# A change to a kernel

A Trainium2 kernel in Tile for eight cores. Each change is traced through the code before it is run; then its result is given, and at the end why.

## The inputs

From the reference program:

~~~python
D_MODEL = 1024
BATCH = 1
SEQ = 256
DEPTH = 2
CTX_LEN = 256
GRID_W = 64
D_MIX = D_MODEL
RET_DIM = D_MIX // 2
DIFF_DIM = D_MIX - RET_DIM
RET_HEADS = 4
RET_HEAD_DIM = RET_DIM // RET_HEADS
DIFF_HEADS = 4
DIFF_V_HEAD = DIFF_DIM // DIFF_HEADS
DIFF_QK_HEAD = DIFF_V_HEAD // 2
D_PROJ = 4 * RET_DIM + 3 * DIFF_DIM
PROJ_SPLITS = [RET_DIM, 2 * RET_DIM, 3 * RET_DIM, 4 * RET_DIM, 4 * RET_DIM + DIFF_DIM, 4 * RET_DIM + 2 * DIFF_DIM]
CHUNK = 128
Q_BLOCK = 128
D_FF = 2816
N_EXPERTS = 8
TOP_K = 2
N_DENSE = (DEPTH + 1) // 2
N_MOE = DEPTH // 2
ROPE_BASE = 10000.0
EPS = 1e-6
kernel_name = "hymba_retnet_diffattn_moe_prefix_block"
~~~

The reference program's inputs, by name, type and shape, before any split over the cores:

~~~text
x: bfloat16 [1, 256, 1024]
c: bfloat16 [1, 1024]
ctx: bfloat16 [1, 256, 1024]
c_ctx: bfloat16 [1024]
ada_w: bfloat16 [2, 1024, 6144]
ada_b: bfloat16 [2, 6144]
norm1_g: bfloat16 [2, 1024]
norm2_g: bfloat16 [2, 1024]
w_in: bfloat16 [2, 1024, 3584]
ret_decay_fwd: bfloat16 [2, 4]
ret_decay_bwd: bfloat16 [2, 4]
ret_gn_g: bfloat16 [2, 512]
diff_qn_g: bfloat16 [2, 64]
diff_kn_g: bfloat16 [2, 64]
lam_q1: bfloat16 [2, 64]
lam_k1: bfloat16 [2, 64]
lam_q2: bfloat16 [2, 64]
lam_k2: bfloat16 [2, 64]
diff_subln_g: bfloat16 [2, 128]
w_out: bfloat16 [2, 1024, 1024]
ffn_w_gate: bfloat16 [1, 1024, 2816]
ffn_w_up: bfloat16 [1, 1024, 2816]
ffn_w_down: bfloat16 [1, 2816, 1024]
router_w: bfloat16 [1, 1024, 8]
router_b: bfloat16 [1, 8]
moe_w_gate: bfloat16 [1, 8, 1024, 2816]
moe_w_up: bfloat16 [1, 8, 1024, 2816]
moe_w_down: bfloat16 [1, 8, 2816, 1024]
~~~

## The kernel

This version passes the check below. Parts that the changes do not touch are left out, as marked.

~~~python
import math
import ml_dtypes
import numpy as np
import concourse.bass as bass
import concourse.tile as tile
from concourse import mybir
BF = mybir.dt.bfloat16
F16 = mybir.dt.float16
F32 = mybir.dt.float32
I32 = mybir.dt.int32
AF = mybir.ActivationFunctionType
OP = mybir.AluOpType
AX = mybir.AxisListType
GROUPS = [list(range(8))]
EPS = 1e-6
C0 = 128
CX = 64
FB = ((0, 128), (128, 128), (256, 96))
NFE = 22
def input_shard_spec():
    c8 = ("core_a", "core_b", "hbm")
    c4 = ("core_a", "core_b")
# ... lines 23 to 35 left out
def _tables():
# ... lines 37 to 40 left out
    def rope(t):
        ang = np.concatenate([(t // 64)[:, None] * inv, (t % 64)[:, None] * inv], 1)
        ang = np.concatenate([ang] * 4, 1).T
        return np.cos(ang), np.sin(ang)
    rt = np.zeros((128, 128))
    for m in range(128):
        if m % 64 < 32:
            rt[m + 32, m] = -1.0
        else:
            rt[m - 32, m] = 1.0
    j = np.broadcast_to(np.arange(256.0), (128, 256))
# ... lines 52 to 66 left out
def kernel(tc: tile.TileContext, ins: dict, outs: list) -> None:
    nc = tc.nc
    ve, sc, gp, te, sy = nc.vector, nc.scalar, nc.gpsimd, nc.tensor, nc.sync
    tb_f32, tb_core, tb_f16, tb_bf = _tables()
    d_f32 = nc.inline_tensor(tb_f32, name="tab_f32")
# ... lines 72 to 78 left out
    with ExitStack() as st:
# ... lines 80 to 82 left out
        ps = st.enter_context(tc.psum_pool(name="ps", bufs=8))
        big = st.enter_context(tc.sbuf_pool(name="big", bufs=1))
        class Region:
            def __init__(self, lo, hi):
                self.lo, self.hi, self.at = lo, hi, lo
            def tile(self, shape, dt, name):
                n = math.prod(shape[1:]) * mybir.dt.size(dt)
                n = -(-n // 32) * 32
                assert self.at + n <= self.hi, (name, self.at, n, self.hi)
                t = big.tile(list(shape), dt, name=name, offset=self.at)
                self.at += n
                return t
        RB = 45056
        r_wg, r_wu, r_wd = (lambda: Region(0, RB)), (lambda: Region(RB, 2 * RB)), (lambda: Region(2 * RB, 3 * RB))
        S_LO, S_MID, S_HI = 3 * RB, 3 * RB + 27648, 3 * RB + 27648 + 14336
        reg_g, reg_u, reg_d = r_wg(), r_wu(), r_wd()
        s_hi0 = Region(S_MID, S_HI)
        def psum(name, dt=F32):
            return ps.tile([128, 2048 // mybir.dt.size(dt)], dt, name=name, tag="ps")
        def warm(n, behind, N=128):
            w = psum("warm")
            for i in range(n):
                m = te.matmul(w[:, :N], identb[:], identb[:, :N], start=True, stop=True)
                tc.add_manual_dep(m.ins, behind.ins.name, NOSYNC, reason="warm")
                behind = m
        def bc(ap, shape):
            return ap.to_broadcast(shape)
        epsc = cst.tile([128, 1], F32, name="epsc")
        ve.memset(epsc[:], EPS)
        LNEXP, SILU = "natural_log_exp_and_others", "silu_and_others"
        loaded, users = [None], []
        NOSYNC = mybir.DependencyInfo(mybir.DependencyClass.NoSync, mybir.DependencyReason.DATA)
        def table(name):
            t = sc.preload_act_table_set(name)
            for u in users:
                tc.add_manual_dep(t.ins, u, NOSYNC, reason="table")
            users.clear()
            loaded[0] = t.ins.name
        def actv(*a, **k):
            i = sc.activation(*a, **k)
            tc.add_manual_dep(i.ins, loaded[0], NOSYNC, reason="table")
            users.append(i.ins.name)
            return i
        table(LNEXP)
        def rsqrt(out, in_, scale=1.0):
            actv(out, in_, AF.Ln, bias=epsc[: out.shape[0]], scale=scale)
            return actv(out, out, AF.Exp, scale=-0.5)
        def silu_exp(out, x, t, behind=None):
            i = actv(t, x, AF.Exp, scale=-1.0)
            if behind is not None:
                tc.add_manual_dep(i.ins, behind.ins.name, NOSYNC, reason="late")
            gp.tensor_scalar(t, t, 1e30, None, OP.min)
            actv(t, t, AF.Ln, bias=1.0)
            actv(t, t, AF.Exp, scale=-1.0)
            ve.tensor_tensor(out, t, x, OP.mult)
        SYNC = mybir.DependencyInfo(mybir.DependencyClass.Sync, mybir.DependencyReason.DATA)
        loads = {}
        def after(anchor, *starts):
            loads.setdefault(anchor, []).extend(starts)
        def reached(anchor, inst):
            for s in loads.pop(anchor, []):
                tc.add_manual_dep(s().ins, inst.ins.name, SYNC, reason=anchor)
        ada0 = reg_u.tile([128, 8, 768], BF, "ada0")
        xn = reg_u.tile([128, 8, 512], F32, "xn")
        u_mark = reg_u.at
        xrow = reg_u.tile([128, 4, 1024], BF, "xrow")
        identb = cst.tile([128, 128], BF, name="identb")
# ... lines 150 to 153 left out
        sel12 = cst.tile([128, 24], BF, name="sel12")
        rowa = cst.tile([28, 128], BF, name="rowa")
        rowb = cst.tile([32, 128], BF, name="rowb")
        rowc = cst.tile([8, 128], BF, name="rowc")
# ... lines 158 to 160 left out
        adaw = [ada0, reg_g.tile([128, 8, 768], BF, "ada1")]
        def load_ada(l, k):
            return sy.dma_start(
                out=adaw[l][:, k : k + 2, :],
                in_=ins["ada_w"][l, 128 * k : 128 * k + 256, :].rearrange("(k p) f -> p k f", p=128),
            )
# ... lines 167 to 169 left out
        for l in range(2):
            reg = (reg_g, reg_d)[l]
            win.append(reg.tile([128, 8, 7, 128], BF, f"win{l}"))
            wout.append(reg.tile([128, 8, 1024], BF, f"wout{l}"))
        def load_win(l, k):
            v = ins["w_in"][l].rearrange("(k p) (g h c) -> h k p g c", p=128, g=7, h=4)
            return sy.dma_start(out=win[l][:, k], in_=v[bass.ds(head, 1), k].rearrange("o p g c -> (o p) g c"))
        def load_win_part(k, g):
            v = ins["w_in"][0].rearrange("(k p) (g h c) -> h g p k c", p=128, g=7, h=4)
            src = v[bass.ds(head, 1), g, :, k : k + 4].rearrange("o p k c -> (o p) k c")
            return sy.dma_start(out=win[0][:, k : k + 4, g], in_=src)
        for i, n in ((0, "norm1_g"), (16, "norm2_g")):
            sy.dma_start(out=rowb[i : i + 16, :], in_=ins[n][:, :].rearrange("l (k p) -> (l k) p", p=128))
        for g in (5, 4, 1, 0):
            load_win_part(0, g)
        dec = cst.tile([128, 4], BF, name="dec")
        pcc = cst.tile([128, 784], F32, name="pcc")
        f32c = cst.tile([128, 896], F32, name="f32c")
        f32n = s_hi0.tile([128, 512], F32, "f32n")
        f16c = cst.tile([128, 512], F16, name="f16c")
        ident, blk64, tri, ones16 = (f16c[:, 128 * i : 128 * i + 128] for i in range(4))
        rtmp = Region(S_LO, S_MID)
        lamv = cst.tile([128, 4, 2, 64], BF, name="lamv")
        def load_decay(i, n):
            return sy.dma_start(out=dec[:, i : i + 2], in_=ins[n][:, :].rearrange("l o -> (l o)").partition_broadcast(128))
        def load_row(i, n, c, w):
            return sy.dma_start(out=rowc[i : i + 2, c : c + w], in_=ins[n][:, :])
        def load_lam(i, n):
            return sy.dma_start(out=lamv[:, i, :, :], in_=ins[n][:, :].partition_broadcast(128))
# ... lines 199 to 217 left out
        rbt = cst.tile([128, 8], BF, name="rbt")
        rwt = cst.tile([128, 8, 8], BF, name="rwt")
        def load_wout(l, k):
            return sy.dma_start(
                out=wout[l][:, k : k + 2],
                in_=ins["w_out"][l, 128 * k : 128 * k + 256, :].rearrange("(k p) f -> p k f", p=128),
            )
        d_mark = reg_d.at
        wfg = reg_d.tile([128, 8, 352], BF, "wfg")
        wfu = reg_d.tile([128, 8, 352], BF, "wfu")
        wfd = s_hi0.tile([128, 3, 1024], BF, "wfd")
        def load_ffn(dst, n, k):
            return sy.dma_start(out=dst[:, k : k + 4], in_=ins[n][0, 128 * k : 128 * k + 512, :].rearrange("(k p) f -> p k f", p=128))
        def load_wfd(i):
            f0, fn = FB[i]
            return sy.dma_start(out=wfd[:fn, i, :], in_=ins["ffn_w_down"][0, f0 : f0 + fn, :])
        def load_router():
            sy.dma_start(out=rbt[:], in_=ins["router_b"][0, :].partition_broadcast(128))
            return sy.dma_start(out=rwt[:], in_=ins["router_w"][0].rearrange("(k p) e -> p k e", p=128))
        ru, rg_, rd = r_wu(), r_wg(), r_wd()
        NP = NFE // 2
        wu, wg, wd = [None] * NP, [None] * NP, [None] * NP
        def load_gu(dst, reg, n, f):
            dst[f] = reg.tile([128, 8, 256], BF, f"{n}{f}")
            return sy.dma_start(out=dst[f][:], in_=ins[n][0, 0, :, 256 * f : 256 * f + 256].rearrange("(k p) f -> p k f", p=128))
        def load_wd(f):
            wd[f] = rd.tile([128, 2, 1024], BF, f"wd{f}")
            return sy.dma_start(out=wd[f][:], in_=ins["moe_w_down"][0, 0, 256 * f : 256 * f + 256, :].rearrange("(f p) d -> p f d", p=128))
# ... lines 246 to 266 left out
        def gather(src, shape, dt, name, reg=None):
            sh = [shape[0], 8] + list(shape[1:])
            dst = reg.tile(sh, dt, name) if reg else act.tile(sh, dt, name=name)
            with tc.collective(replica_groups=GROUPS, shared_outs=[dst[:]], sems=1) as cc:
                cc.remote_dma_broadcast_einops(dst[:], src[:], remote_sem=cc.sems[0], repeat="R p f -> S p R f")
                cc.wait_inc(cc.sems[0], 16, acquire=[dst[:]])
            return dst
        def gather_h(srcs, nx, name, regs, pieces):
            dst = [reg.tile([128, 8 * nx, 8, 32], F16, f"{name}{n}") for n, reg in enumerate(regs)]
            flat = []
            for d, src, n in zip(dst, srcs, pieces):
                m = 8 * nx // n
                flat += [(d[:, m * i : m * i + m], src.rearrange("p (a j) -> p a j", j=32)[:, m * i : m * i + m]) for i in range(n)]
            with tc.collective(replica_groups=GROUPS, shared_outs=[d[:] for d in dst], sems=len(flat)) as cc:
                for i, (d, src) in enumerate(flat):
                    cc.remote_dma_broadcast_einops(d, src, remote_sem=cc.sems[i], repeat="R p a j -> S p a R j")
                for i, (d, _) in enumerate(flat):
                    cc.wait_inc(cc.sems[i], 16, acquire=[d])
            return [lambda k, d=d: d[:, nx * k : nx * k + nx].rearrange("p x S j -> p (x S j)") for d in dst]
        def gather_t(src, name, reg):
            dst = reg.tile([128, 8, 8, 32], F16, name)
            sv = src.rearrange("p (a j) -> p a j", j=32)
            with tc.collective(replica_groups=GROUPS, shared_outs=[dst[:]], sems=2) as cc:
                for i in range(2):
                    cc.remote_dma_broadcast_einops(
                        dst[:, 4 * i : 4 * i + 4], sv[:, 4 * i : 4 * i + 4], remote_sem=cc.sems[i], repeat="R p a j -> S p a R j"
                    )
                for i in range(2):
                    cc.wait_inc(cc.sems[i], 16, acquire=[dst[:, 4 * i : 4 * i + 4]])
            return dst[:].rearrange("p k S j -> p k (S j)")
        def alltoall(src, F, name, reg=None, dst=None):
            dst = dst or (reg.tile([128, 8, F], F16, name) if reg else act.tile([128, 8, F], F16, name=name))
            with tc.collective(replica_groups=GROUPS, shared_outs=[dst[:]], sems=1) as cc:
                cc.remote_dma_broadcast_einops(dst[:], src[:], remote_sem=cc.sems[0], rearrange="R p S f -> S p R f")
                cc.wait_inc(cc.sems[0], 16, acquire=[dst[:]])
            return dst
        def ada(l, behind=None):
            mp = psum(f"mp{l}")
            for k in range(8):
                for i in range(6):
                    m = te.matmul(mp[:, 2 * i : 2 * i + 2], adaw[l][:, k, 128 * i : 128 * i + 128], silc[:, k, :], start=(k == i == 0), stop=False)
                    if k == i == 0 and behind:
                        tc.add_manual_dep(m.ins, behind, NOSYNC, reason="late")
            mine = cst.tile([128, 12], F32, name=f"modmine{l}")
            te.matmul(mp[:, 0:12], rowa[:12, :], sel12[:12, 12 * l : 12 * l + 12], start=False, stop=True)
            i = sc.copy(mine[:], mp[:, 0:12])
            reached(f"mod{l}", i)
            return mine
        def ada_gather(l, mine):
            full = gather(mine, [128, 12], F32, f"mod{l}")
            modt[l] = full[:].rearrange("p r (i v) -> p (r i) v", v=2)
        def mod(l, j):
            return modt[l][:, 8 * j : 8 * j + 8, :]
        ab = {}
        def make_ab(l):
            for n, (g, js, jc) in enumerate(((g1[l], 0, 1), (g2[l], 3, 4))):
                a = cst.tile([128, 8, 2], F32, name=f"A{l}{n}")
                i = ve.scalar_tensor_tensor(a[:], mod(l, jc), 1.0, bc(g.unsqueeze(2), [128, 8, 2]), OP.add, OP.mult)
                if n == 0:
                    ab[l, "inst"] = i
                ab[l, n] = (a, mod(l, js))
        order = {}
        def pin(inst):
            e = inst.ins.engine
            if e in order:
                tc.add_manual_dep(inst.ins, order[e], NOSYNC, reason="order")
            order[e] = inst.ins.name
            return inst
        onesb = cst.tile([128, 128], BF, name="onesb")
        ve.memset(onesb[:], 1.0 / 1024)
        one1 = rtmp.tile([128, 128], F32, "one1")
        gp.memset(one1[:], 1.0)
        identf = cst.tile([128, 128], F32, name="identf")
# ... lines 340 to 343 left out
        xsq = rtmp.tile([128, 4], F32, "xsq")
        xr_ = rtmp.tile([128, 4], F32, "xr_")
        dg = rtmp.tile([128, 4, 128], F32, "dg")
        rstx = rtmp.tile([128, 512], F32, "rstx")
        junks = [rtmp.tile([128, 1024], BF, f"junkx{b}") for b in range(2)]
# ... lines 349 to 351 left out
        cola = cst.tile([128, 28], F32, name="cola")
        th = cst.tile([128, 16], F32, name="th")
        silc = cst.tile([128, 8, 2], F16, name="silc")
        def squares(x):
            b = 2 * x
            pin(actv(junks[0][:], xrow[:, b], AF.Square, accum_out=xsq[:, b : b + 1]))
            pin(ve.scalar_tensor_tensor(junks[1][:], xrow[:, b + 1], 1.0, xrow[:, b + 1], OP.mult, OP.mult, accum_out=xsq[:, b + 1 : b + 2]))
        def transposes(x):
            for i in range(2):
                for k in range(4):
                    for b in range(2):
                        pin(te.transpose(
                            xps[x][i][:, 256 * k + 128 * b : 256 * k + 128 * b + 128],
                            xrow[:, 2 * x + b, 128 * (4 * i + k) : 128 * (4 * i + k) + 128],
                            identb[:],
                        ))
        def factors(x):
            bs = slice(2 * x, 2 * x + 2)
            pin(actv(xr_[:, bs], xsq[:, bs], AF.Ln, bias=epsc[:], scale=1.0 / 1024))
            pin(actv(xr_[:, bs], xr_[:, bs], AF.Exp, scale=-0.5))
        def diagonals(x):
            for b in range(2):
                pin(ve.tensor_scalar(dg[:, 2 * x + b], identf[:], xr_[:, 2 * x + b : 2 * x + b + 1], None, OP.mult))
        def spread_factors(x):
            for b in range(2):
                pin(te.matmul(rxp[x][:, 128 * b : 128 * b + 128], one1[:], dg[:, 2 * x + b], start=True, stop=True))
            pin(sc.copy(rstx[:, 256 * x : 256 * x + 256], rxp[x][:, 0:256]))
        def normed(x, i):
            v = xps[x][i][:].rearrange("p (k f) -> p k f", k=4)
            xs = slice(256 * x, 256 * x + 256)
            pin(ve.tensor_tensor(xn[:, 4 * i : 4 * i + 4, xs], v, bc(rstx[:, xs].unsqueeze(1), [128, 4, 256]), OP.mult))
# ... lines 383 to 405 left out
        spread_factors(1)
        mine0 = ada(0, order[mybir.EngineType.PE])
        normed(1, 0)
        normed(1, 1)
        ada_gather(0, mine0)
        xres = act.tile([128, 8, 2, 32], F32, name="xres")
        tpb = psum("tpb", BF)
        warm(30, te.transpose(tpb[:, 0:32], rowb[:], identb[:32, :32]))
        cols = cst.tile([128, 32], F32, name="cols")
        sc.copy(cols[:], tpb[:, 0:32])
        g1 = [cols[:, 8 * l : 8 * l + 8] for l in range(2)]
        g2 = [cols[:, 16 + 8 * l : 24 + 8 * l] for l in range(2)]
        make_ab(0)
        behind = ab[0, "inst"].ins.name
        def late(inst):
            tc.add_manual_dep(inst.ins, behind, NOSYNC, reason="late")
        reg_u.at = u_mark
        h0 = reg_u.tile([128, 8, 512], F16, "h0")
        h0lo = reg_u.tile([128, 8, 512], F16, "h0lo")
        A, B = ab[0, 0]
        h32 = [rtmp.tile([128, 512], F32, f"h32{i}") for i in range(3)]
        def hi_part(k, x):
            xs = slice(256 * x, 256 * x + 256)
            if k % 2 and x:
                pin(ve.tensor_scalar(h0[:, k, xs], xn[:, k, xs], A[:, k, x : x + 1], B[:, k, x : x + 1], OP.mult, OP.add))
            else:
                pin(actv(h0[:, k, xs], xn[:, k, xs], AF.Identity, scale=A[:, k, x : x + 1], bias=B[:, k, x : x + 1]))
        def lo_part(k):
            t = h32[k % 3]
            for x in range(2):
                xs = slice(256 * x, 256 * x + 256)
                pin(ve.tensor_scalar(t[:, xs], xn[:, k, xs], A[:, k, x : x + 1], B[:, k, x : x + 1], OP.mult, OP.add))
            i = gp.tensor_tensor(h0lo[:, k], t[:], h0[:, k], OP.subtract) if k % 2 else pin(ve.tensor_tensor(h0lo[:, k], t[:], h0[:, k], OP.subtract))
            return i.ins.name
        done_lo = 0
# ... lines 441 to 449 left out
        def pool_late(inst):
            tc.add_manual_dep(inst.ins, pool_free, NOSYNC, reason="late")
# ... lines 452 to 458 left out
        lnt = cst.tile([128, 4], F32, name="lnt")
        lg = cst.tile([128, 4], F32, name="lg")
        absd = cst.tile([128, 4], F32, name="absd")
# ... lines 462 to 464 left out
        mn = cst.tile([128, 4], F32, name="mn")
# ... lines 466 to 468 left out
        lgb = cst.tile([128, 4], F32, name="lgb")
        ve.tensor_scalar(lgb[:], lg[:], 256.0, lnks, OP.mult, OP.add)
        nlg = cst.tile([128, 4], F32, name="nlg")
        ve.tensor_scalar(nlg[:], lg[:], -1.0, None, OP.mult)
        kscol = cst.tile([128, 1], F32, name="kscol")
        ve.memset(kscol[:], lnks)
        dtab = [cst.tile([128, 4, 128], F32, name=f"D{l}") for l in range(2)]
        def make_dtab(l, behind):
            D = dtab[l]
# ... lines 478 to 486 left out
            for i in acts:
                tc.add_manual_dep(i.ins, behind, NOSYNC, reason="late")
# ... lines 489 to 492 left out
        nlam = [cst.tile([128, 1], F32, name=f"nlam{l}") for l in range(2)]
        lam_i = [0.8 - 0.6 * float(np.exp(-0.3 * l)) for l in range(2)]
        def make_lam(pin):
            lp = cst.tile([128, 4, 64], F32, name="lp")
            pin(ve.tensor_tensor(lp[:, 0:2], lamv[:, 0], lamv[:, 1], OP.mult))
            pin(ve.tensor_tensor(lp[:, 2:4], lamv[:, 2], lamv[:, 3], OP.mult))
            ls = cst.tile([128, 4], F32, name="ls")
            pin(ve.tensor_reduce(ls[:], lp[:], AX.X, OP.add))
            pin(actv(ls[:], ls[:], AF.Exp))
            for l in range(2):
                ve.scalar_tensor_tensor(nlam[l][:], ls[:, 2 + l : 3 + l], -lam_i[l], ls[:, l : l + 1], OP.add, OP.subtract)
        sclc = cst.tile([128, 8], F32, name="sclc")
        marks = {}
        def make_ropes(behind):
            tpc = psum("tpc", BF)
            i = te.transpose(tpc[:, 0:8], rowc[:], identb[:8, :8])
            marks["tpc"] = i.ins.name
            tc.add_manual_dep(i.ins, behind.ins.name, NOSYNC, reason="late")
            colc = cst.tile([128, 8], F32, name="colc")
            late(ve.tensor_copy(colc[:], tpc[:, 0:8]))
            late(ve.tensor_copy(sclc[:, 0:2], colc[:, 0:2]))
            for l in range(2):
                late(ve.tensor_scalar(sclc[:, 2 + l : 3 + l], colc[:, 2 + l : 3 + l], 1.0 - lam_i[l], None, OP.mult))
            late(ve.tensor_scalar(sclc[:, 4:6], colc[:, 4:6], 0.125, None, OP.mult))
            late(ve.tensor_copy(sclc[:, 6:8], colc[:, 6:8]))
        dtmp = [s_hi0.tile([128, 2, 128], F32, f"dtmp{i}") for i in range(5)]
        make_dtab(0, behind)
        def mixer(l, hk, hlok, hkb, hq, hloq):
            nx = 2 if l == 0 else 1
            nq = 128 * nx
            W = win[l]
            reg = Region(S_LO, S_MID)
            cosk, sink = rope_k[l]
            def mw(shape, dt, name):
                return reg.tile(shape, dt, name + str(l))
# ... lines 528 to 534 left out
            qf = mw([128, 128], F32, "qf")
            room = Region(RB, RB + 28672) if l == 0 else Region(S_LO, reg.at)
            rsk = [mw([128, 512], F32, f"rsk{c}") for c in range(2)]
            rsq = mw([128, 4], F32, "rsq")
            def lw(shape, dt, name):
                return room.tile(shape, dt, name + str(l))
# ... lines 541 to 549 left out
            rq16 = mw([128, 256], F16, "rq16")
            sc.copy(rk16[:], rkp[:])
            sc.copy(rq16[:, :nq], rqp[:, :nq])
            gth = mw([128, 256], F32, "gth")
            sg = mw([128, 256], F32, "sg")
# ... lines 555 to 557 left out
            for k in range(8):
                i = te.matmul(dkp[:], W[:, k, 5], hlok(k), start=False, stop=(k == 7))
                if k == 4 and l == 0:
                    tc.add_manual_dep(i.ins, marks["tpc"], NOSYNC, reason="late")
                te.matmul(dqp[:, :nq], W[:, k, 4], hloq(k), start=False, stop=(k == 7))
            gps = psum("gps")
            for k in range(8):
                i = te.matmul(gps[:, :nq], W[:, k, 3], hq(k), start=(k == 0), stop=(k == 7))
            order = {mybir.EngineType.PE: i.ins.name}
            def pin(inst):
                e = inst.ins.engine
                if e in order:
                    tc.add_manual_dep(inst.ins, order[e], NOSYNC, reason="order")
                order[e] = inst.ins.name
                return inst
            def mm(*a, **k):
                return pin(te.matmul(*a, **k))
            def act_(*a, **k):
                return pin(actv(*a, **k))
            def rsqrt_(out, in_, scale=1.0):
                act_(out, in_, AF.Ln, bias=epsc[:], scale=scale)
                return act_(out, out, AF.Exp, scale=-0.5)
            def keep(n):
                w = psum("warm")
                for _ in range(n):
                    mm(w[:, 0:128], identb[:], identb[:], start=True, stop=True)
# ... lines 584 to 587 left out
            def v_block(b):
                vps[b] = psum("vp")
                for k in range(8):
                    mm(vps[b][:, 0:256], hkb(k, b), W[:, k, 2:7:4, :], start=(k == 0), stop=(k == 7))
            def v_copy(b):
                act_(vr[:, b], vps[b][:, 0:128], AF.Identity, accum_out=vs[:, b : b + 1])
                pin(sc.copy(v16[:, b, 128:256], vps[b][:, 128:256]))
            def v_center(b, n):
                bs = slice(b, b + n)
                pin(ve.scalar_tensor_tensor(v16[:, bs, 0:128], bc(vs[:, bs].unsqueeze(2), [128, n, 128]), -1.0 / 128, vr[:, bs], OP.mult, OP.add))
# ... lines 598 to 632 left out
            act_(rsk[0][:], msk[0][:], AF.Ln, bias=epsc[:], scale=1.0 / 64)
            khi_done = pin(sc.copy(khi[:, 0:256], kf[:]))
            pin(sc.copy(qhi[:, 0:128], qf[:]))
            act_(rsk[0][:], rsk[0][:], AF.Exp, scale=-0.5)
            v_block(1)
# ... lines 638 to 645 left out
            send = act.tile([128, 8, 32 * nx], F16, name=f"mixs{l}")
# ... lines 647 to 650 left out
            nks = [128 * nb for nb in nbs]
            p16 = [(lw if l == 0 else mw)([128, 2, 512], F16, f"p16{x}") for x in xs]
            s32 = [[(lw if l == 0 else mw)([128, nks[x]], F32, f"s32{x}{c}") for c in range(2)] for x in xs]
            stat = mw([128, 16], F32, "stat")
            sums, mx, nmx, rc = (stat[:, 4 * i : 4 * i + 4] for i in range(4))
            sp = {}
            def scores(x):
                q = slice(128 * x, 128 * x + 128)
                sp[x] = [psum("sp"), psum("sp")]
                for qa, ka in ((qhi, khi), (qlo, khi), (qhi, klo)):
                    for c in range(2):
                        pp = slice(64 * c, 64 * c + 64)
                        mm(sp[x][c][:, : nks[x]], qa[pp, q], ka[pp, kks[x]], start=(qa is qhi and ka is khi), stop=(ka is klo))
            def softmax(x):
                for c in range(2):
                    j = 2 * x + c
                    col = lambda t: t[:, j : j + 1]
                    pin(ve.tensor_tensor_reduce(s32[x][c][:], sp[x][c][:, : nks[x]], rsk[c][:, kks[x]], 1.0, -3.0e38, OP.mult, OP.max, col(mx)))
                    pin(ve.tensor_scalar(col(nmx), col(mx), -1.0, col(rsq), OP.mult, OP.mult))
                    act_(p16[x][:, c, : nks[x]], s32[x][c][:], AF.Exp, scale=col(rsq), bias=col(nmx), accum_out=col(sums))
            dg = [[lw([128, 128], F16, f"dg{x}{c}") for c in range(2)] for x in xs]
            def shares(x):
                for c in range(2):
                    j = 2 * x + c
                    pin(ve.reciprocal(rc[:, j : j + 1], sums[:, j : j + 1]))
                    if c:
                        pin(ve.tensor_scalar(dg[x][c][:], ident, rc[:, j : j + 1], nlam[l][:], OP.mult, OP.mult))
                    else:
                        pin(ve.tensor_scalar(dg[x][c][:], ident, rc[:, j : j + 1], None, OP.mult))
            rs, sd, at, ob = {}, {}, {}, {}
            def ret_scores(x):
                rs[x] = psum("rs")
                for b in range(nbs[x]):
                    t = 128 * (k0s[x] + b)
                    mm(rs[x][:, 128 * b : 128 * b + 128], rk16[:, t : t + 128], rq16[:, 128 * x : 128 * x + 128], start=True, stop=True)
            def decays(x):
                nb = nbs[x]
                sd[x] = lw([128, nb, 128], F16, f"sd{x}")
                pin(ve.tensor_tensor(sd[x][:], rs[x][:, : nks[x]].rearrange("p (b q) -> p b q", q=128), dtab[l][:, 0:nb], OP.mult))
            def weights(x):
                at[x] = lw([128, nks[x]], F16, f"atb{x}")
                banks = [psum("at") for _ in range(nbs[x] // 2)]
                for c in range(2):
                    for b in range(nbs[x]):
                        mm(
                            banks[b // 2][:, 128 * (b % 2) : 128 * (b % 2) + 128],
                            p16[x][:, c, 128 * b : 128 * b + 128],
                            dg[x][c][:],
                            start=(c == b % 2 == 0),
                            stop=(c == b % 2 == 1),
                        )
                for i, p in enumerate(banks):
                    pin((sc.copy if i else ve.tensor_copy)(at[x][:, 256 * i : 256 * i + 256], p[:, 0:256]))
            def attended(t, x):
                if t not in ob:
                    ob[t] = psum(f"ob{t}")
                nb = nbs[x]
                for b in range(nb):
                    w = at[x][:, 128 * b : 128 * b + 128] if t else sd[x][:, b]
                    mm(ob[t][:, 128 * x : 128 * x + 128], v16[:, k0s[x] + b, 128 * t : 128 * t + 128], w, start=(b == 0), stop=(b == nb - 1))
            zt, rt_, ss = {}, {}, {}
            def out_z(t):
                zt[t] = lw([128, nq], F32, f"z{t}")
                if t:
                    pin(ve.tensor_scalar(zt[t][:], ob[t][:, :nq], sclc[:, 2 + l : 3 + l], None, OP.mult))
                else:
                    pin(ve.scalar_tensor_tensor(zt[t][:], ob[t][:, :nq], sclc[:, l : l + 1], sg[:, :nq], OP.mult, OP.mult))
            def out_sq(t):
                s2 = lw([128, nq], BF, f"s2{t}")
                act_(s2[:], ob[t][:, :nq], AF.Square)
                ss[t] = psum("oss")
                mm(ss[t][:, :nq], onesb[:], s2[:], start=True, stop=True)
            def out_send(t):
                split = lambda ap: ap.rearrange("p (x S i) -> p x S i", x=nx, S=8)
                i = pin(ve.tensor_tensor(sv[:, t], split(zt[t][:]), split(rt_[t][:]), OP.mult))
                if t:
                    reached(f"mix{l}", i)
# ... lines 728 to 737 left out
            v_block(3)
            keep(24 if nx == 2 else 16)
            v_copy(2)
            v_copy(3)
# ... lines 742 to 761 left out
            out_sq(1)
            keep(30 if nx == 2 else 24)
            pin(ve.tensor_tensor(sg[:, :nq], gth[:, :nq], gps[:, :nq], OP.mult))
            out_z(0)
            out_z(1)
            for t in range(2):
                rt_[t] = lw([128, nq], F32, f"r{t}")
                act_(rt_[t][:], ss[t][:, :nq], AF.Ln, bias=epsc[:], scale=8.0)
            for t in range(2):
                khi_done = act_(rt_[t][:], rt_[t][:], AF.Exp, scale=-0.5)
                out_send(t)
            if l == 0:
                make_dtab(1, khi_done.ins.name)
            recv = alltoall(send, 32 * nx, f"mixr{l}")
            ops = [psum("op0"), psum("op1")]
            nt = 32 * nx
            for d in range(8):
                for c in range(8):
                    t, h = divmod(c, 4)
                    i = te.matmul(
                        ops[d // 4][:, nt * (d % 4) : nt * (d % 4) + nt],
                        wout[l][:, c, 128 * d : 128 * d + 128],
                        recv[:, 2 * h : 2 * h + 2, 16 * nx * t : 16 * nx * (t + 1)].rearrange("p s (x i) -> p x s i", x=nx),
                        start=(c == 0),
                        stop=(c == 7),
                    )
            done = i
            def update(ks):
                o = ops[ks.start // 4][:, 0 : 4 * nt].rearrange("p (k x j) -> p k x j", k=4, x=nx)
                tmp = wk.tile([128, 4, nx, 32], F32, name=f"tmpo{l}")
                ve.tensor_tensor(tmp[:], o, bc(mod(l, 2)[:, ks, 0:nx].unsqueeze(3), [128, 4, nx, 32]), OP.mult)
                xr = xres[:, ks, 0:nx]
                return ve.tensor_tensor(xr, xr, tmp[:], OP.add)
            return update, done
        def norm_own(l, n, nx, update, lo=False):
            A, B = ab[l, n]
            T = 32 * nx
            sq = wk.tile([128, 8, 64], BF, name="sqo")
            h = wk.tile([128, 8, 2, 32], F32, name="hown")
            r = wk.tile([128, 64], F32, name="rown")
            o = wk.tile([128, 512], F16, name="own16")[:, : 8 * T]
            o2 = wk.tile([128, 512], F16, name="own16lo")[:, : 8 * T]
            sp = psum("ssq")
            hf = h[:].rearrange("p k x i -> p k (x i)")
            halves = (slice(0, 4), slice(4, 8))
            last = None
            def pin(inst):
                nonlocal last
                if last is not None:
                    tc.add_manual_dep(inst.ins, last, NOSYNC, reason="order")
                last = inst.ins.name
                return inst
            for ks in halves:
                pin(update(ks))
                actv(sq[:, ks, :T].rearrange("p k (x i) -> p k x i", x=nx), xres[:, ks, 0:nx, :], AF.Square)
            for k in range(8):
                i = te.matmul(sp[:, :T], onesb[:], sq[:, k, :T], start=(k == 0), stop=(k == 7))
            for ks in halves:
                pin(ve.tensor_tensor(h[:, ks, 0:nx], xres[:, ks, 0:nx, :], bc(A[:, ks, 0:nx].unsqueeze(3), [128, 4, nx, 32]), OP.mult))
            rsqrt(r[:, :T], sp[:, :T])
            ov, o2v = (t.rearrange("p (k x i) -> p k x i", k=8, x=nx) for t in (o, o2))
            m = 2 if nx == 2 else 4
            for k in range(0, 8, m):
                ks = slice(k, k + m)
                pin(ve.tensor_tensor(hf[:, ks, :T], hf[:, ks, :T], bc(r[:, :T].unsqueeze(1), [128, m, T]), OP.mult))
                Bb = bc(B[:, ks, 0:nx].unsqueeze(3), [128, m, nx, 32])
                e = pin(ve.tensor_tensor(ov[:, ks], h[:, ks, 0:nx], Bb, OP.add))
            if nx == 1:
                reached("h3", e)
            if lo:
                for ks in halves:
                    Bb = bc(B[:, ks, 0:nx].unsqueeze(3), [128, 4, nx, 32])
                    pin(ve.tensor_tensor(h[:, ks, 0:nx], h[:, ks, 0:nx], Bb, OP.add))
                    pin(ve.tensor_tensor(o2v[:, ks], h[:, ks, 0:nx], ov[:, ks], OP.subtract))
            return o, o2, i
        def xq(src):
            return lambda k: src[:, k].rearrange("p (x t) -> p x t", x=2)[:, :, bass.ds(half * 128, 128)]
        update, done = mixer(0, lambda k: h0[:, k], lambda k: h0lo[:, k], lambda k, b: h0[:, k, 128 * b : 128 * b + 128], xq(h0), xq(h0lo))
        mine1 = ada(1, done.ins.name)
        h2, _, done = norm_own(0, 1, 2, update)
        warm(30, done)
        table(SILU)
        reg = Region(S_LO, S_MID)
        (h2a,) = gather_h([h2], 2, "h2all", [reg], (4,))
        ada_gather(1, mine1)
        a16 = reg.tile([128, 3, 512], F16, "affn")
        slf0 = None
        for f, (f0, fn) in enumerate(FB):
            gpm, upm = psum("gpm"), psum("upm")
            for k in range(8):
                for w, pt in ((wfg, gpm), (wfu, upm)):
                    i = te.matmul(pt[:fn, :], w[:, k, f0 : f0 + fn], h2a(k), start=(k == 0), stop=(k == 7))
                    if f == k == 0 and w is wfg:
                        reached("h2", i)
            sl = reg.tile([128, 512], F16, f"slf{f}") if f < 2 else slf0
            slf0 = sl if f == 0 else slf0
            actv(sl[:fn], gpm[:fn, :], AF.Silu)
            ve.tensor_tensor(a16[:fn, f], sl[:fn], upm[:fn, :], OP.mult)
        rreg = Region(S_LO, S_MID)
        yr = [rreg.tile([128, 8, 256], F16, f"yrecv{c}") for c in range(2)]
        with tc.collective(replica_groups=GROUPS, shared_outs=[t[:] for t in yr], sems=2) as cc:
            for c in range(2):
                ys = reg.tile([128, 8, 256], F16, f"ysend{c}")
                for d in range(4):
                    D = 4 * c + d
                    yp = psum("yp")
                    for f, (f0, fn) in enumerate(FB):
                        i = te.matmul(yp[:], wfd[:fn, f, 128 * D : 128 * D + 128], a16[:fn, f], start=(f == 0), stop=(f == 2))
                    for x in range(2):
                        dst = ys[:, :, 64 * d + 32 * x : 64 * d + 32 * x + 32]
                        src = yp[:, 256 * x : 256 * x + 256].rearrange("p (S j) -> p S j", S=8)
                        gate = mod(0, 5)[:, D, x : x + 1]
                        if x:
                            last = ve.tensor_scalar(dst, src, gate, None, OP.mult)
                        else:
                            actv(dst, src, AF.Identity, scale=gate)
                reached(f"y{c}", last)
                cc.remote_dma_broadcast_einops(yr[c][:], ys[:], remote_sem=cc.sems[c], rearrange="R p S f -> S p R f")
                cc.wait_inc(cc.sems[c], 16, acquire=[yr[c][:]])
        table(LNEXP)
        make_ab(1)
        warm(40, i)
        yps = [psum("ysum0"), psum("ysum1")]
        def update(ks):
            c = ks.start // 4
            for r in range(8):
                te.matmul(yps[c][:, 0:256], ident, yr[c][:, r], start=(r == 0), stop=(r == 7))
            xr = xres[:, ks]
            return ve.tensor_tensor(xr, xr, yps[c][:, 0:256].rearrange("p (k x i) -> p k x i", k=4, x=2), OP.add)
        h1, h1lo, done = norm_own(1, 0, 2, update, lo=True)
        warm(40, done)
        s_hi1 = Region(S_MID, S_HI)
        reg_d.at = d_mark
        h1a, h1l = gather_h([h1, h1lo], 2, "h1all", [reg_d, s_hi1], (4, 2))
        def sq_(src):
            return lambda k: src(k)[:, 0:256].rearrange("p (S j) -> p S j", S=8)[:, :, bass.ds(half * 16, 16)]
        update, done = mixer(1, h1a, h1l, lambda k, b: h1a(k)[:, 128 * b : 128 * b + 128], sq_(h1a), sq_(h1l))
        h3, _, done = norm_own(1, 1, 1, update)
        h3_done = done
        warm(30, done)
        table(SILU)
        reg = Region(S_LO, S_MID)
        h3a = gather_t(h3, "h3all", reg)
        lgp = psum("lgp")
        lt = act.tile([128, 2, 8], F32, name="lt")
        for b in range(2):
            for k in range(8):
                i = te.matmul(lgp[:, 8 * b : 8 * b + 8], h3a[:, k, 128 * b : 128 * b + 128], rwt[:, k, :], start=(k == 0), stop=(k == 7))
        htok = reg.tile([128, 2, 1024], F16, "htok")
        for b in range(2):
            for c in range(2):
                hp = psum("hp", F16)
                for k in range(4):
                    te.transpose(hp[:, 128 * k : 128 * k + 128], h3a[:, 4 * c + k, 128 * b : 128 * b + 128], ident)
                sc.copy(htok[:, b, 512 * c : 512 * c + 512], hp[:, 0:512])
        ve.tensor_tensor(lt[:], lgp[:, 0:16].rearrange("p (b e) -> p b e", b=2), bc(rbt[:].unsqueeze(1), [128, 2, 8]), OP.add)
        mx8 = act.tile([128, 2, 8], F32, name="mx8")
        for b in range(2):
            ve.max(mx8[:, b], lt[:, b])
        v1, v2 = mx8[:, :, 0], mx8[:, :, 1]
        le = lt[:, :, bass.ds(pid, 1)].rearrange("p b o -> p (b o)")
        sel16 = act.tile([128, 2], F16, name="sel16")
        ve.tensor_tensor(sel16[:], le, v2, OP.is_ge)
        pop = psum("pop")
        te.matmul(pop[:, 0:1], tri, sel16[:, 0:1], start=True, stop=True)
        te.matmul(pop[:, 1:2], tri, sel16[:, 1:2], start=True, stop=False)
        te.matmul(pop[:, 1:2], ones16, sel16[:, 0:1], start=False, stop=True)
        te.matmul(pop[:, 2:3], ones16, sel16[:, 0:1], start=True, stop=False)
        te.matmul(pop[:, 2:3], ones16, sel16[:, 1:2], start=False, stop=True)
        pos = act.tile([128, 3], F32, name="pos")
        ve.tensor_copy(pos[:], pop[:, 0:3])
        cnt = act.tile([128, 1], I32, name="cnt")
        ve.tensor_copy(cnt[:], pos[:, 2:3])
        sel = act.tile([128, 2], F32, name="sel")
        ve.tensor_copy(sel[:], sel16[:])
        ed = act.tile([128, 2], F32, name="ed")
        gate = act.tile([128, 2], F32, name="gate")
        ve.tensor_tensor(ed[:], v1, v2, OP.add)
        ve.scalar_tensor_tensor(ed[:], ed[:], -0.5, le, OP.mult, OP.add)
        actv(ed[:], ed[:], AF.Tanh)
        ve.tensor_scalar(ed[:], ed[:], 0.5, 0.5, OP.mult, OP.add)
        ve.tensor_tensor(gate[:], ed[:], sel[:], OP.mult)
        zs = [reg.tile([128, 8, 128], F16, f"zsend{c}") for c in range(2)]
        n = C0
        oreg = Region(S_MID, S_HI)
        zr = [oreg.tile([128, 8, 128], F16, f"zrecv{c}") for c in range(2)]
        P, Pg = (reg.tile([128, 2, n], F16, nm) for nm in ("P", "Pg"))
        sla, slb = (reg.tile([128, n], F32, nm) for nm in ("sla", "slb"))
        ae = reg.tile([128, NFE, n], F16, "ae")
        y16 = reg.tile([128, 1024], F16, "ye")
        hs = reg.tile([128, 8, n], F16, "hs")
        pgt = reg.tile([128, 256], F16, "pgt")
        zacc = oreg.tile([128, 8, 256], F16, "zacc")
        aex = oreg.tile([128, NFE, CX], F16, "aex")
        hsx = oreg.tile([128, 8, CX], F16, "hsx")
        yxt = reg.tile([128, 8, CX], F16, "yxt")
        yx = reg.tile([CX, 1024], F16, "yx")
        pgx = oreg.tile([CX, 256], F16, "pgx")
        posx = act.tile([128, 2], F32, name="posx")
        i = gp.memset(zacc[:], 0.0)
        tc.add_manual_dep(i.ins, h3_done.ins.name, NOSYNC, reason="late")
        def one_hot(dst, n, at, weight):
            for b in range(2):
                ve.tensor_scalar(dst[:, b, :n], jrow[:, 0:n], at[:, b : b + 1], weight[:, b : b + 1], OP.is_equal, OP.mult)
        def rows_in(dst, n, at):
            one_hot(P, n, at, sel)
            m = 512 // n
            for k4 in range(0, 8, m):
                hsp = psum("hsp")
                for k in range(k4, k4 + m):
                    for b in range(2):
                        te.matmul(hsp[:, n * (k - k4) : n * (k - k4) + n], htok[:, b, 128 * k : 128 * k + 128], P[:, b, :n], start=(b == 0), stop=(b == 1))
                (ve.tensor_copy if k4 else sc.copy)(dst[:, k4 : k4 + m], hsp[:].rearrange("p (k n) -> p k n", k=m))
        def gate_up(dst, src, n):
            for f in range(NFE):
                eg, eu = psum("eg"), psum("eu")
                for w, pt in ((wg, eg), (wu, eu)):
                    for k in range(8):
                        te.matmul(pt[:, :n], w[f // 2][:, k, 128 * (f % 2) : 128 * (f % 2) + 128], src[:, k], start=(k == 0), stop=(k == 7))
                s_ = (sla, slb)[f % 2]
                actv(s_[:, :n], eg[:, :n], AF.Silu)
                ve.tensor_tensor(dst[:, f], s_[:, :n], eu[:, :n], OP.mult)
        def gates(dst, n, at):
            one_hot(Pg, n, at, gate)
            ptp = psum("ptp", F16)
            for b in range(2):
                te.transpose(ptp[:n, 128 * b : 128 * b + 128], Pg[:, b, :n], ident)
            ve.tensor_copy(dst[:n], ptp[:n, 0:256])
        def down_half(c, yp, fs):
            for f in fs:
                i = te.matmul(yp[:n], ae[:, f], wd[f // 2][:, f % 2, 512 * c : 512 * c + 512], start=(f == 0), stop=(f == NFE - 1))
            return i
        def down_copy(c, yp):
            ve.tensor_copy(y16[:n, 512 * c : 512 * c + 256], yp[:n, 0:256])
            sc.copy(y16[:n, 512 * c + 256 : 512 * c + 512], yp[:n, 256:512])
        def extra_rows():
            rows_in(hsx, CX, posx)
            gate_up(aex, hsx, CX)
            gates(pgx, CX, posx)
            ve.tensor_scalar(posx[:], posx[:], float(-CX), None, OP.add)
            yp = psum("yxp")
            for d in range(8):
                for f in range(NFE):
                    te.matmul(yp[:, CX * d : CX * d + CX], wd[f // 2][:, f % 2, 128 * d : 128 * d + 128], aex[:, f], start=(f == 0), stop=(f == NFE - 1))
            sc.copy(yxt[:], yp[:].rearrange("p (d n) -> p d n", d=8))
            yt = psum("yxt", F16)
            for d in range(8):
                te.transpose(yt[:CX, 128 * d : 128 * d + 128], yxt[:, d], ident)
            ve.tensor_copy(yx[:], yt[:CX, :])
            for d in range(0, 8, 2):
                zp = psum("zxp")
                for e in range(2):
                    te.matmul(zp[:, 256 * e : 256 * e + 256], yx[:, 128 * (d + e) : 128 * (d + e) + 128], pgx[:], start=True, stop=True)
                ve.tensor_tensor(zacc[:, d : d + 2], zacc[:, d : d + 2], zp[:].rearrange("p (d t) -> p d t", d=2), OP.add)
        rows_in(hs, n, pos)
        ve.tensor_scalar(posx[:], pos[:, 0:2], float(-C0), None, OP.add)
        gate_up(ae, hs, n)
        gates(pgt, n, pos)
        yp = [psum("yep0"), psum("yep1")]
        down_half(0, yp[0], range(NFE))
        engines = [mybir.EngineType.PE, mybir.EngineType.Activation, mybir.EngineType.DVE, mybir.EngineType.Pool, mybir.EngineType.SP]
        nrows = nc.values_load(cnt[0:1, 0:1], engines=engines, min_val=0, max_val=256)
        with tc.If(nrows > C0):
            with tc.For_i(C0, nrows, CX):
                extra_rows()
        NF0 = 3
        reg = r_wg()
        x4 = reg.tile([128, 8, 32], BF, "x4")
        orow = [reg.tile([32, 512], BF, f"orow{c}") for c in range(2)]
        oall = [reg.tile([32, 8, 512], BF, f"oall{c}") for c in range(2)]
        ov = outs[0][0].rearrange("(s S i) d -> s i S d", s=2, S=8)
        def finish(c):
            ks = slice(4 * c, 4 * c + 4)
            sp = psum("zsum")
            for r in range(8):
                te.matmul(sp[:, 0:128], ident, zr[c][:, r], start=(r == 0), stop=(r == 7))
            ve.tensor_tensor(x4[:, ks], sp[:, 0:128].rearrange("p (k i) -> p k i", i=32), xres[:, ks, 0, :], OP.add)
            tp = psum("tpo", BF)
            for k in range(4):
                te.transpose(tp[:32, 128 * k : 128 * k + 128], x4[:, 4 * c + k, :], identb[:])
            (ve.tensor_copy if c else sc.copy)(orow[c][:], tp[:32, 0:512])
        def store(c):
            for s in range(2):
                sy.dma_start(out=ov[s][:, :, 512 * c : 512 * c + 512], in_=oall[c][16 * s : 16 * s + 16])
        with tc.collective(replica_groups=GROUPS, shared_outs=[t[:] for t in (*zr, *oall)], sems=4) as cc:
            def send(c):
                cc.remote_dma_broadcast_einops(zr[c][:], zs[c][:], remote_sem=cc.sems[c], rearrange="R p S f -> S p R f")
            def spread(c):
                cc.remote_dma_broadcast_einops(oall[c][:], orow[c][:], remote_sem=cc.sems[2 + c], repeat="R p f -> S p R f")
            def wait(i):
                cc.wait_inc(cc.sems[i], 16, acquire=[(*zr, *oall)[i][:]])
            for c in range(2):
                if c:
                    down_half(1, yp[1], range(NF0, NFE))
                down_copy(c, yp[c])
                zps = [psum("zp") for _ in range(4)]
                for d, zp in enumerate(zps):
                    m = te.matmul(zp[:, 0:256], ident, zacc[:, 4 * c + d], start=True, stop=False)
                if c == 0:
                    m = down_half(1, yp[1], range(NF0))
                for d, zp in enumerate(zps):
                    D = 4 * c + d
                    i = te.matmul(zp[:, 0:256], y16[:n, 128 * D : 128 * D + 128], pgt[:n], start=False, stop=True)
                    tc.add_manual_dep(i.ins, m.ins.name, NOSYNC, reason="order")
                    dst = zs[c][:, :, 32 * d : 32 * d + 32]
                    src = zp[:, 0:256].rearrange("p (S t) -> p S t", S=8)
                    g5 = mod(1, 5)[:, D, 0:1]
                    if d % 2:
                        ve.tensor_scalar(dst, src, g5, None, OP.mult)
                    else:
                        actv(dst, src, AF.Identity, scale=g5)
                send(c)
                if c == 0:
                    wait(0)
            finish(0)
            spread(0)
            wait(1)
            finish(1)
            spread(1)
            wait(2)
            wait(3)
        for c in range(2):
            store(c)
~~~

## The check

Each version is built for the chip and then run in the instruction-level simulator with its race detector on. The run must end, and the outputs must be finite and agree with the reference within bounds. A version can fail by a data race, a semaphore race, a deadlock, NaN or inf, wrong values, a read of memory that it has not written, or a refusal by the build. The simulator fills memory that was never written with NaN and refuses most reads of bytes that still belong to an earlier tile. Tile gives a tile its slot at its first write; tiles of one tag take their slots in the order in which the code first writes them, while other ready work may be reordered; a deadlock over slots is found when the kernel is built.

## Change 1, to the kernel above

~~~diff
--- before.py
+++ after.py
@@ -991,9 +991,12 @@
             for f in fs:
                 i = te.matmul(yp[:n], ae[:, f], wd[f // 2][:, f % 2, 512 * c : 512 * c + 512], start=(f == 0), stop=(f == NFE - 1))
             return i
-        def down_copy(c, yp):
-            ve.tensor_copy(y16[:n, 512 * c : 512 * c + 256], yp[:n, 0:256])
-            sc.copy(y16[:n, 512 * c + 256 : 512 * c + 512], yp[:n, 256:512])
+        def down_copy(c, yp, behind):
+            for i in (
+                ve.tensor_copy(y16[:n, 512 * c : 512 * c + 256], yp[:n, 0:256]),
+                sc.copy(y16[:n, 512 * c + 256 : 512 * c + 512], yp[:n, 256:512]),
+            ):
+                tc.add_manual_dep(i.ins, behind.ins.name, NOSYNC, reason="order")
         def extra_rows():
             rows_in(hsx, CX, posx)
             gate_up(aex, hsx, CX)
@@ -1053,10 +1056,10 @@
             for c in range(2):
                 if c:
                     down_half(1, yp[1], range(NF0, NFE))
-                down_copy(c, yp[c])
                 zps = [psum("zp") for _ in range(4)]
                 for d, zp in enumerate(zps):
                     m = te.matmul(zp[:, 0:256], ident, zacc[:, 4 * c + d], start=True, stop=False)
+                down_copy(c, yp[c], m)
                 if c == 0:
                     m = down_half(1, yp[1], range(NF0))
                 for d, zp in enumerate(zps):
~~~

### Trace

1. The hunks.
 - Hunk 1: `down_copy(c, yp)` becomes `down_copy(c, yp, behind)`. The same DVE copy and ACT copy run, from `yp[:n, 0:256]` and `yp[:n, 256:512]` into two quarters of `y16`. Each gets a NOSYNC edge on `behind`.
 - Hunk 2: in the final loop, the call moves from before the four "zp" tiles to after their `ident` matmuls, with `m` as third argument. Tag "ps" (8 bufs), `y16`, `zps` and `yp` are touched. No shape, index or collective semaphore changes.

2. Names and operands. `m` is assigned by `m = te.matmul(zp[:, 0:256], ident, zacc[:, 4 * c + d], start=True, stop=False)` four times before the call, so at both trips it is the d=3 matmul of that trip. It has `.ins`, as the later `m.ins.name` shows. `ve.tensor_copy` and `sc.copy` return objects with `.ins`, since `late(ve.tensor_copy(...))` and `pin(sc.copy(...))` use it. The helper's `i` is local, so the caller's `i` is not disturbed. Inside, `yp` is one tile, passed as `yp[c]`. Operands are unchanged: fp32 PSUM reads and F16 SBUF writes on DVE and ACT, both legal.

3. Does a NOSYNC edge replace an ordering the copies need? The copies read what `down_half` wrote. At c=0 that is f=0..21 into `yp[0]`; at c=1 it is f=0..2 from trip 0 and f=3..21 from `down_half(1, yp[1], range(NF0, NFE))`. Both are traced before the copies, so Tile tracks the read-after-write on `yp[c]` and generates its wait. The manual edge names a different instruction, `zp` d=3, whose output the copies never touch. A missing semaphore on that edge leaves no shared bytes unordered. The question closes at the tracked access to `yp[:n, ...]`.

4. Is `y16` still written before its reads? The reader is `i = te.matmul(zp[:, 0:256], y16[:n, 128 * D : 128 * D + 128], pgt[:n], start=False, stop=True)`. At c=0, D=0..3 reads columns 0..511; the copies write 0..255 and 256..511. At c=1, D=4..7 reads 512..1023, written as 512..767 and 768..1023. The call still precedes this loop in the code, so the dependency is read-after-write and not reversed.

5. PSUM slots by first write. Trip 0: `yep0` was written earlier and is held. Then zp0..zp3, then `yep1` at `down_half(1, yp[1], range(NF0))`. That is six live tiles of eight. Can the now-later copy starve zp0..zp3? They need four slots beside `yep0`; the earlier `eg`, `eu`, `ptp` and `hsp` tiles are released by readers that do not depend on `down_copy`. Seven slots can serve them.

6. Trip 1. zp4 and zp5 can take the remaining two slots. zp6 and zp7 need releases: `yep0` is freed by `down_copy(0)`, and zp0..zp3 by `actv`/`tensor_scalar` into `zs[0]`. Does any of these wait on trip 1's `m`? `down_copy(0)` waits on zp3's ident matmul only, and the `zs[0]` writers wait on trip 0's final matmuls. `yep1` stays held until after zp7 starts, giving five tiles needed together, under eight. So `down_copy(1)` waiting on zp7 forms no slot cycle. In `finish(0)`, `zsum` and `tpo` come after and take slots freed from trip 0.

7. Is there a dependency cycle through PE? At c=0: ident matmuls → copies → y16 matmuls; also `down_half(1)` f=0..2 → y16 matmuls. The ident matmuls need `zacc` and `ident`, not `y16`. At c=1 `m` stays zp7's ident matmul, and the edge from each y16 matmul to it points backward. All edges run forward in code order. The queue order on PE puts ident matmuls before the y16 matmuls that wait for the copies.

8. Accumulation and bank conflicts. Each zp group opens with `start=True` in its own bank and closes with `stop=True`; `yep1`'s matmuls between them write another bank. By the Trainium skill's PSUM page, a first matmul clears bits only over its own bank, so the open zp groups keep theirs. The DVE and ACT copies both read one bank of `yp[c]` over the same partitions, and that page says such concurrent reads collide. The Tile tracker serializes same-bank accesses of two engines within a tensor, and the new edges do not remove that ordering.

9. Control flow and collective: both ends of the new edges lie after the `tc.If` block and inside the same collective body. `send(c)`, the waits and `zs` writes keep their order, so semaphore counts of 16 are untouched.

10. Weighing: the riskiest access is the delayed read of `yp[1]`, whose bank stays occupied while zp4..zp7 take slots. It closes on trip 0's releases, `dst = zs[c][...]` reads and `down_copy(0)`, none dependent on trip 1. The change is expected to alter scheduling only, and the forecast is a pass.

Verdict before the run: it passes the check (chance of passing: 91 in 100).

### Result

The version deadlocked.

~~~text
concourse.bass_interp.DeadlockException: Deadlock detected!
Tile oall0_3109 (needed by I-3111, InstRemoteDMABroadcastHostgenTriggerAnt from kernel.py::1049) is waiting for a slot of tag 'offset=2560 bytes=8192 bufs=1 align_bytes=32' of pool 'big' (bufs=1); live tiles on the bytes of that tag's free slots: moe_w_gate0_1181, moe_w_gate1_1183, moe_w_gate2_1362.
Tile oall1_3110 (needed by I-3111, InstRemoteDMABroadcastHostgenTriggerAnt from kernel.py::1049) is waiting for a slot of tag 'offset=10752 bytes=8192 bufs=1 align_bytes=32' of pool 'big' (bufs=1); live tiles on the bytes of that tag's free slots: moe_w_gate2_1362, moe_w_gate3_1366, moe_w_gate4_1370.
Tile hsp_2437 (needed by I-2422, BassTileConditionalBlock from kernel.py::1027) is waiting for a slot of tag 'ps' of pool 'ps' (bufs=8); only 1 of that tag's slots is held (by yep0_2384), but this control-flow block can't start until as many are free as its body uses.
If the tiles on a line above must be live at the same time, raise bufs= for their tag or give some of them another tag.
If tiles on the same bytes must be live at the same time, give one of them other bytes, for example with offset= or a larger ring window.
Core 0, ins I-3117, InstMatmult from kernel.py::1061 deadlocked waiting for instruction I-3093, InstTensorTensor from kernel.py::1018 to complete in instruction I-3117
Core 0, ins I-3117, InstMatmult from kernel.py::1061 deadlocked waiting for instruction I-3103, InstMatmult from kernel.py::1017 to start in instruction I-3117
Core 0, ins I-3118, InstMatmult from kernel.py::1061 deadlocked waiting for instruction I-3093, InstTensorTensor from kernel.py::1018 to complete in instruction I-3118
Core 0, ins I-3118, InstMatmult from kernel.py::1061 deadlocked waiting for instruction I-3117, InstMatmult from kernel.py::1061 to start in instruction I-3118
[cut]
~~~

## Trying a fix

`BassTileConditionalBlock` I-2422 cannot start: its first tile `hsp_2437` is refused while `yep0_2384` holds one of the eight "ps" slots, so the body needs all eight. `yep0` is freed by `down_copy(0)`, which formerly could run ahead of the block. The new edge puts both copies behind `m`, zp3's ident matmul; it reads `zacc`, which the block rewrites. I-3117 and I-3118 (line 1061, those matmuls) wait for I-3093, the `zacc` add at 1018 inside the block. Thus block, `yep0` slot, copy, `m`, block. The `oall0`/`oall1` lines follow from it, their bytes being gate weights the block reads; the list is cut. A repair can let `yep0` be emptied before the block. Dropping the edge at c=0 alone does so; at c=1 both ends follow the block, and the edge stays.

~~~diff
--- before.py
+++ after.py
@@ -997,5 +997,6 @@
                 sc.copy(y16[:n, 512 * c + 256 : 512 * c + 512], yp[:n, 256:512]),
             ):
-                tc.add_manual_dep(i.ins, behind.ins.name, NOSYNC, reason="order")
+                if behind is not None:
+                    tc.add_manual_dep(i.ins, behind.ins.name, NOSYNC, reason="order")
         def extra_rows():
             rows_in(hsx, CX, posx)
@@ -1060,5 +1061,5 @@
                 for d, zp in enumerate(zps):
                     m = te.matmul(zp[:, 0:256], ident, zacc[:, 4 * c + d], start=True, stop=False)
-                down_copy(c, yp[c], m)
+                down_copy(c, yp[c], m if c else None)
                 if c == 0:
                     m = down_half(1, yp[1], range(NF0))
~~~

At c=0 the copies depend only on `down_half(0)`, and the block never touches `y16`, so they can be scheduled while the block waits and free `yep0`. They are traced after the zp matmuls, but share no tile with them. At c=1 zp7 needs at most slots freed by trip 0, with `yep1` the only extra holder. The remaining risk is the scheduler not pulling the later-traced copies forward; that looks small. Chance of passing: 91 in 100.

The patched version passed the check.

The pass confirms that the copies of `yp[0]` can again be ordered ahead of the block, though the version was not run on a chip. The patch cures the fault and gives up the edge at c=0; the moved call and the edge at c=1 stay. Another place, untried: empty `yep0` into spare SBUF before the branch and write `y16` from there behind `m`.

## Why change 1 failed

The rule comes from the message: a control-flow block starts only when as many slots are free as its body uses. At n=64 the body first-writes one `hsp`, 44 `eg`/`eu`, `ptp`, `yxp`, `yxt` and four `zxp`, 52 tiles on 8 slots, and seven did not satisfy it. Before the change the copies had no dependence on `zacc`, so their place after the `If` in the code did no harm.

On a chip. The build stops while the instructions are being ordered, so no program exists and nothing reaches a chip.

The trace in hindsight. Step 9 went wrong in what it took from "both ends of the new edges lie after the `tc.If` block". That is true of the instructions, but `m` reads a tile that `extra_rows` adds to, so the edge reaches back into the block. Step 7 came to the same place, "The ident matmuls need `zacc` and `ident`, not `y16`", and did not ask who writes `zacc`. Its "All edges run forward in code order" left out the slot edge, by which the block waits for a copy that the code writes after it.

Step 5 counted slots only after the block: "Seven slots can serve them" assumed that the conditional body needs no slots of its own at its start. Counting the "ps" tiles in `extra_rows`, with one slot still held, would have raised the question; that the block starts only with its slots free is the builder's rule.

Step 6 says `down_copy(0)` waits "on zp3's ident matmul only" and does not follow that matmul's own waits. Step 10 speaks of `dst = zs[c][...]` reads; those lines write `zs` and read `zp`. It also names the delayed read of `yp[1]` as the riskiest access. The fatal one is the delayed read of `yp[0]`: the patched version keeps the edge for `yp[1]` and passes.

To carry over. When a new order edge delays the last reader of a pool tile written before an `If`, trace the edge's source back through what it waits for: if that leads into the block, as where the block writes one of its operands, the tile stays held across the block, and the slots the body uses must fit beside it.
